# Expert-phase token gathers: a four-deep buffer ring, relocated on-chip buffers and rederived semaphore counts

A Trainium2 kernel in raw Bass, reviewed for correctness before it was run.

## The reference

~~~python
import math
import jax, jax.numpy as jnp
from jax import lax
import numpy as np
D_MODEL = 1024
BATCH = 1
SEQ = 512
DEPTH = 1
SSM_WIDTH = D_MODEL // 2
ATTN_WIDTH = D_MODEL - SSM_WIDTH
SSM_GROUP = 16
SSM_GROUPS = SSM_WIDTH // SSM_GROUP
SSM_STATE = 64
DT_MIN = 1e-3
DT_MAX = 1e-1
DA_HEADS = 4
DA_VDIM = ATTN_WIDTH // DA_HEADS
DA_QKDIM = DA_VDIM // 2
Q_BLOCK = 128
ROPE_THETA = 10000.0
MEM_LEN = 256
X_HEADS = 4
X_HEAD_DIM = D_MODEL // X_HEADS
N_EXPERTS = 64
TOP_K = 8
N_EXPERT_GROUPS = 8
TOPK_GROUPS = 4
D_EXPERT = D_MODEL // 4
D_SHARED = D_EXPERT
ROUTED_SCALE = 2.5
MOE_BLOCK = 128
EPS = 1e-6
kernel_name = "hybrid_s5_diffattn_moe_layer"
def rmsnorm(x, g):
    xf = x.astype(jnp.float32)
    y = xf * lax.rsqrt(jnp.mean(xf * xf, axis=-1, keepdims=True) + EPS)
    return (y * g.astype(jnp.float32)).astype(x.dtype)
def rope(x, positions):
    d = x.shape[-1]
    inv = ROPE_THETA ** (-jnp.arange(0, d, 2, dtype=jnp.float32) / d)
    ang = positions.astype(jnp.float32)[:, None, :, None] * inv
    cos, sin = jnp.cos(ang), jnp.sin(ang)
    xf = x.astype(jnp.float32)
    x1, x2 = xf[..., : d // 2], xf[..., d // 2:]
    return jnp.concatenate([x1 * cos - x2 * sin, x2 * cos + x1 * sin], axis=-1).astype(x.dtype)
def s5_mixer(u, a_re, a_im, log_dt, b_re, b_im, c_re, c_im, d_skip, w_glu):
    bsz, seqlen, _ = u.shape
    f32 = jnp.float32
    uf = u.astype(f32).reshape(bsz, seqlen, SSM_GROUPS, SSM_GROUP)
    lr, li = a_re.astype(f32), a_im.astype(f32)
    dt = jnp.exp(log_dt.astype(f32))[:, None]
    mag = jnp.exp(lr * dt)
    ab_re, ab_im = mag * jnp.cos(li * dt), mag * jnp.sin(li * dt)
    den = lr * lr + li * li
    zr, zi = ab_re - 1.0, ab_im
    k_re = (zr * lr + zi * li) / den
    k_im = (zi * lr - zr * li) / den
    br, bi = b_re.astype(f32), b_im.astype(f32)
    bb_re = k_re[..., None] * br - k_im[..., None] * bi
    bb_im = k_re[..., None] * bi + k_im[..., None] * br
    bu_re = jnp.einsum('blgc,gpc->blgp', uf, bb_re)
    bu_im = jnp.einsum('blgc,gpc->blgp', uf, bb_im)
    a_full_re = jnp.broadcast_to(ab_re, bu_re.shape)
    a_full_im = jnp.broadcast_to(ab_im, bu_im.shape)
    def combine(e1, e2):
        ar1, ai1, br1, bi1 = e1
        ar2, ai2, br2, bi2 = e2
        return (ar2 * ar1 - ai2 * ai1,
                ar2 * ai1 + ai2 * ar1,
                ar2 * br1 - ai2 * bi1 + br2,
                ar2 * bi1 + ai2 * br1 + bi2)
    _, _, xs_re, xs_im = lax.associative_scan(combine, (a_full_re, a_full_im, bu_re, bu_im), axis=1)
    y = (jnp.einsum('blgp,gcp->blgc', xs_re, c_re.astype(f32))
         - jnp.einsum('blgp,gcp->blgc', xs_im, c_im.astype(f32)))
    y = y.reshape(bsz, seqlen, SSM_WIDTH) + d_skip.astype(f32) * u.astype(f32)
    y = jax.nn.gelu(y)
    y = y * jax.nn.sigmoid(y @ w_glu.astype(f32))
    return y.astype(u.dtype)
def diff_attention(q, k, v, positions, lam_q1, lam_k1, lam_q2, lam_k2, g_sub, lambda_init):
    bsz, seqlen, _ = q.shape
    q = q.reshape(bsz, seqlen, 2 * DA_HEADS, DA_QKDIM).transpose(0, 2, 1, 3)
    k = k.reshape(bsz, seqlen, 2 * DA_HEADS, DA_QKDIM).transpose(0, 2, 1, 3)
    v = v.reshape(bsz, seqlen, DA_HEADS, DA_VDIM).transpose(0, 2, 1, 3)
    q = rope(q, positions) * (DA_QKDIM ** -0.5)
    k = rope(k, positions)
    f32 = jnp.float32
    lam = (jnp.exp(jnp.sum(lam_q1.astype(f32) * lam_k1.astype(f32)))
           - jnp.exp(jnp.sum(lam_q2.astype(f32) * lam_k2.astype(f32))) + lambda_init)
    n_blocks = seqlen // Q_BLOCK
    qb = q.reshape(bsz, 2 * DA_HEADS, n_blocks, Q_BLOCK, DA_QKDIM).transpose(2, 0, 1, 3, 4)
    kpos = jnp.arange(seqlen)
    def block(args):
        qi, bi = args
        s = jnp.einsum('bhqd,bhkd->bhqk', qi, k).astype(f32)
        qpos = bi * Q_BLOCK + jnp.arange(Q_BLOCK)
        s = jnp.where(kpos[None, :] <= qpos[:, None], s, jnp.finfo(f32).min)
        p = jax.nn.softmax(s, axis=-1).reshape(bsz, DA_HEADS, 2, Q_BLOCK, seqlen)
        w = p[:, :, 0] - lam * p[:, :, 1]
        return jnp.einsum('bhqk,bhkd->bhqd', w.astype(v.dtype), v)
    o = lax.map(block, (qb, jnp.arange(n_blocks)))
    o = o.transpose(1, 0, 3, 2, 4).reshape(bsz, seqlen, DA_HEADS, DA_VDIM)
    o = rmsnorm(o, g_sub) * (1.0 - lambda_init)
    return o.reshape(bsz, seqlen, ATTN_WIDTH)
def cross_attention(hq, m, wq, wk, wv, wo):
    bsz, seqlen, _ = hq.shape
    q = (hq @ wq).reshape(bsz, seqlen, X_HEADS, X_HEAD_DIM)
    k = (m @ wk).reshape(bsz, m.shape[1], X_HEADS, X_HEAD_DIM)
    v = (m @ wv).reshape(bsz, m.shape[1], X_HEADS, X_HEAD_DIM)
    s = jnp.einsum('blhd,bmhd->bhlm', q, k).astype(jnp.float32) * (X_HEAD_DIM ** -0.5)
    p = jax.nn.softmax(s, axis=-1)
    o = jnp.einsum('bhlm,bmhd->blhd', p.astype(v.dtype), v).reshape(bsz, seqlen, D_MODEL)
    return o @ wo
def moe(hn, w_router, router_bias, w_gate, w_up, w_down, ws_gate, ws_up, ws_down):
    bsz, seqlen, d = hn.shape
    n_tok = bsz * seqlen
    t = hn.reshape(n_tok, d)
    f32 = jnp.float32
    scores = jax.nn.sigmoid((t @ w_router).astype(f32))
    biased = scores + router_bias.astype(f32)
    per_group = N_EXPERTS // N_EXPERT_GROUPS
    grp_score = lax.top_k(biased.reshape(n_tok, N_EXPERT_GROUPS, per_group), 2)[0].sum(-1)
    _, gidx = lax.top_k(grp_score, TOPK_GROUPS)
    gmask = jnp.any(gidx[..., None] == jnp.arange(N_EXPERT_GROUPS), axis=1)
    masked = jnp.where(jnp.repeat(gmask, per_group, axis=1), biased, -jnp.inf)
    _, eidx = lax.top_k(masked, TOP_K)
    gw = jnp.take_along_axis(scores, eidx, axis=1)
    gw = gw / jnp.sum(gw, axis=-1, keepdims=True) * ROUTED_SCALE
    n_assign = n_tok * TOP_K
    e_flat = eidx.reshape(n_assign)
    tok_flat = jnp.arange(n_assign, dtype=jnp.int32) // TOP_K
    g_flat = gw.reshape(n_assign)
    order = jnp.argsort(e_flat)
    e_sorted, tok_sorted, g_sorted = e_flat[order], tok_flat[order], g_flat[order]
    counts = jnp.bincount(e_flat, length=N_EXPERTS)
    start = jnp.cumsum(counts) - counts
    padded = ((counts + MOE_BLOCK - 1) // MOE_BLOCK) * MOE_BLOCK
    pend = jnp.cumsum(padded)
    pstart = pend - padded
    dest = pstart[e_sorted] + jnp.arange(n_assign) - start[e_sorted]
    n_slots = n_assign + N_EXPERTS * MOE_BLOCK
    n_blocks = n_slots // MOE_BLOCK
    tok_buf = jnp.full((n_slots,), n_tok, jnp.int32).at[dest].set(tok_sorted)
    g_buf = jnp.zeros((n_slots,), f32).at[dest].set(g_sorted)
    block_e = jnp.minimum(jnp.searchsorted(pend, jnp.arange(n_blocks) * MOE_BLOCK, side='right'),
                          N_EXPERTS - 1)
    t_pad = jnp.concatenate([t, jnp.zeros((1, d), t.dtype)], axis=0)
    def expert_block(args):
        tok, g, e = args
        xb = t_pad[tok]
        hid = jax.nn.silu(xb @ w_gate[e]) * (xb @ w_up[e])
        return (hid @ w_down[e]) * g[:, None].astype(xb.dtype)
    yb = lax.map(expert_block, (tok_buf.reshape(n_blocks, MOE_BLOCK),
                                g_buf.reshape(n_blocks, MOE_BLOCK), block_e))
    routed = jax.ops.segment_sum(yb.reshape(n_slots, d), tok_buf, num_segments=n_tok + 1)[:n_tok]
    shared = (jax.nn.silu(t @ ws_gate) * (t @ ws_up)) @ ws_down
    return (routed + shared).reshape(bsz, seqlen, d)
def setup_inputs(seed: int = 0) -> dict:
    key = jax.random.key(seed)
    ks = iter(jax.random.split(key, 64))
    f32 = jnp.float32
    def nrm(shape, scale):
        return jax.random.normal(next(ks), shape, f32) * scale
    def gain(shape):
        return 1.0 + 0.02 * jax.random.normal(next(ks), shape, f32)
    L, G, P, C = DEPTH, SSM_GROUPS, SSM_STATE, SSM_GROUP
    inp = {}
    inp["x"] = jax.random.normal(next(ks), (BATCH, SEQ, D_MODEL), f32)
    inp["mem"] = jax.random.normal(next(ks), (BATCH, MEM_LEN, D_MODEL), f32)
    offs = jax.random.randint(next(ks), (BATCH, 1), 0, 1024, jnp.int32)
    inp["positions"] = (jnp.arange(SEQ, dtype=jnp.int32)[None, :] + offs).astype(jnp.int32)
    inp["g_mix"] = gain((L, D_MODEL))
    inp["w_in"] = nrm((L, D_MODEL, SSM_WIDTH + 3 * ATTN_WIDTH), D_MODEL ** -0.5)
    inp["a_re"] = -0.5 + 0.01 * jax.random.normal(next(ks), (L, G, P), f32)
    inp["a_im"] = jnp.pi * jnp.arange(P, dtype=f32) + 0.01 * jax.random.normal(next(ks), (L, G, P), f32)
    inp["log_dt"] = jax.random.uniform(next(ks), (L, G), f32, math.log(DT_MIN), math.log(DT_MAX))
    inp["b_re"] = nrm((L, G, P, C), (2.0 * C) ** -0.5)
    inp["b_im"] = nrm((L, G, P, C), (2.0 * C) ** -0.5)
    inp["c_re"] = nrm((L, G, C, P), (2.0 * P) ** -0.5)
    inp["c_im"] = nrm((L, G, C, P), (2.0 * P) ** -0.5)
    inp["d_skip"] = nrm((L, SSM_WIDTH), 1.0)
    inp["w_glu"] = nrm((L, SSM_WIDTH, SSM_WIDTH), SSM_WIDTH ** -0.5)
    inp["g_ssm_out"] = gain((L, SSM_WIDTH))
    inp["lam_q1"] = nrm((L, DA_QKDIM), 0.1)
    inp["lam_k1"] = nrm((L, DA_QKDIM), 0.1)
    inp["lam_q2"] = nrm((L, DA_QKDIM), 0.1)
    inp["lam_k2"] = nrm((L, DA_QKDIM), 0.1)
    inp["g_sub"] = gain((L, DA_VDIM))
    inp["w_out"] = nrm((L, D_MODEL, D_MODEL), D_MODEL ** -0.5)
    inp["g_x"] = gain((L, D_MODEL))
    inp["g_mem"] = gain((L, D_MODEL))
    inp["wq_x"] = nrm((L, D_MODEL, D_MODEL), D_MODEL ** -0.5)
    inp["wk_x"] = nrm((L, D_MODEL, D_MODEL), D_MODEL ** -0.5)
    inp["wv_x"] = nrm((L, D_MODEL, D_MODEL), D_MODEL ** -0.5)
    inp["wo_x"] = nrm((L, D_MODEL, D_MODEL), D_MODEL ** -0.5)
    inp["g_ffn"] = gain((L, D_MODEL))
    inp["w_router"] = nrm((L, D_MODEL, N_EXPERTS), D_MODEL ** -0.5)
    inp["router_bias"] = nrm((L, N_EXPERTS), 0.01)
    inp["w_gate"] = nrm((L, N_EXPERTS, D_MODEL, D_EXPERT), D_MODEL ** -0.5)
    inp["w_up"] = nrm((L, N_EXPERTS, D_MODEL, D_EXPERT), D_MODEL ** -0.5)
    inp["w_down"] = nrm((L, N_EXPERTS, D_EXPERT, D_MODEL), D_EXPERT ** -0.5)
    inp["ws_gate"] = nrm((L, D_MODEL, D_SHARED), D_MODEL ** -0.5)
    inp["ws_up"] = nrm((L, D_MODEL, D_SHARED), D_MODEL ** -0.5)
    inp["ws_down"] = nrm((L, D_SHARED, D_MODEL), D_SHARED ** -0.5)
    inp["g_final"] = gain((D_MODEL,))
    return inp
def reference(x, mem, positions, g_mix, w_in, a_re, a_im, log_dt, b_re, b_im, c_re, c_im,
              d_skip, w_glu, g_ssm_out, lam_q1, lam_k1, lam_q2, lam_k2, g_sub, w_out,
              g_x, g_mem, wq_x, wk_x, wv_x, wo_x, g_ffn, w_router, router_bias,
              w_gate, w_up, w_down, ws_gate, ws_up, ws_down, g_final):
    h = x
    for l in range(DEPTH):
        lambda_init = 0.8 - 0.6 * math.exp(-0.3 * l)
        a = rmsnorm(h, g_mix[l])
        z = a @ w_in[l]
        u = z[..., :SSM_WIDTH]
        q = z[..., SSM_WIDTH:SSM_WIDTH + ATTN_WIDTH]
        k = z[..., SSM_WIDTH + ATTN_WIDTH:SSM_WIDTH + 2 * ATTN_WIDTH]
        v = z[..., SSM_WIDTH + 2 * ATTN_WIDTH:]
        y_ssm = rmsnorm(s5_mixer(u, a_re[l], a_im[l], log_dt[l], b_re[l], b_im[l],
                                 c_re[l], c_im[l], d_skip[l], w_glu[l]), g_ssm_out[l])
        y_att = diff_attention(q, k, v, positions, lam_q1[l], lam_k1[l], lam_q2[l], lam_k2[l],
                               g_sub[l], lambda_init)
        h = h + jnp.concatenate([y_ssm, y_att], axis=-1) @ w_out[l]
        h = h + cross_attention(rmsnorm(h, g_x[l]), rmsnorm(mem, g_mem[l]),
                                wq_x[l], wk_x[l], wv_x[l], wo_x[l])
        h = h + moe(rmsnorm(h, g_ffn[l]), w_router[l], router_bias[l], w_gate[l], w_up[l],
                    w_down[l], ws_gate[l], ws_up[l], ws_down[l])
    return rmsnorm(h, g_final)
_drawn_inputs = setup_inputs
def setup_inputs(seed=0):
    import zlib
    import numpy as np
    out = dict(_drawn_inputs(seed))
    spreads = {}
    factors = {'a_re': 8.0, 'g_x': 3.18, 'g_mem': 3.209, 'g_final': 2.679}
    for name, (base, spread) in spreads.items():
        noise = np.random.default_rng([zlib.crc32(name.encode()), seed]).standard_normal(out[name].shape)
        drawn = base * np.exp(spread * noise) if base else spread * noise
        out[name] = __import__('jax').numpy.asarray(drawn.astype(out[name].dtype))
    for name, factor in factors.items():
        out[name] = (out[name] * factor).astype(out[name].dtype)
    return out
~~~

## The kernel before

This version passed the check below.

Parts that the change does not touch are left out, as marked.

~~~python
import math
from contextlib import ExitStack
import numpy as np
import concourse.bass as bass
from concourse import mybir
ALU = mybir.AluOpType
ACT = mybir.ActivationFunctionType
AX = mybir.AxisListType
F32 = mybir.dt.float32
I32 = mybir.dt.int32
U32 = mybir.dt.uint32
P = 128
D = 1024
S = 512
NT = S // P
NC_D = D // P
SW = 512
G, GC, NS = 32, 16, 64
NPR = G // 2
CH = 8
NCH = S // CH
HEADS, DQ = 4, 64
MEM = 256
NE, TOPK, NG, KG = 64, 8, 8, 4
PER = NE // NG
DE = 256
SLOTS = P
PASSES = S // SLOTS
EPS = 1e-6
LAMBDA0 = 0.8 - 0.6 * math.exp(0.0)
BIG = 1e30
GELU_C = math.sqrt(2.0 / math.pi)
TWO_PI = 2.0 * math.pi
# ... lines 34 to 36 left out
ROUND = 12582912.0
PI_MAX = 3.1415925
C_ID, C_ONE, C_CAUSAL, C_FREQ, C_SLOT, C_BEFORE = 0, 128, 192, 320, 352, 356
NCONST = 420
# ... lines 41 to 52 left out
INPUTS = ["x", "mem", "positions", "g_mix", "w_in", "a_re", "a_im", "log_dt", "b_re", "b_im", "c_re", "c_im",
# ... lines 54 to 56 left out
R_LDT, R_ARE, R_AIM, R_GMIX, R_GX, R_GMEM, R_GFFN, R_GSSM, R_GSUB, NROWS = 0, 16, 32, 48, 56, 64, 72, 80, 84, 85
def hybrid_layer(nc, t, consts, out):
    ctx = ExitStack()
    def sb(name, shape, dt=F32):
        return ctx.enter_context(nc.sbuf_tensor(name, shape, dt))
    def sem(name):
        return ctx.enter_context(nc.semaphore(name))
# ... lines 64 to 74 left out
    ps = ctx.enter_context(nc.psum_tensor("ps", [P, 8, 512], F32))
# ... lines 76 to 81 left out
    causal = cst[:, C_CAUSAL:C_CAUSAL + P]
    def view(base, off, *dims):
        n = int(np.prod(dims))
        v = base[:, off:off + n]
# ... lines 86 to 90 left out
    K = 256
# ... lines 92 to 108 left out
    tr2 = view(kvx, 12 * K, NPR, NCH)
    un = tok[0:NCH, :].rearrange("p (s d) -> p s d", s=CH)
    ut = view(act_t, 0, G, NCH)
    rot = [view(act_t, 8 * K, NPR, NCH), view(act_t, 12 * K, NPR, NCH)]
    y3 = view(ya, 0, NT, SW)
    qt = view(act_t, 8 * K, HEADS, S)
    kt = z3[:, :, SW:2 * SW]
    wt = view(act_t, 0, 2, NT, P)
    gl = [view(ringf, i * 8 * K, NT, SW) for i in range(4)]
    ygt = view(ringf, 32 * K, 4, S)
    dsk = view(ringf, 40 * K, SW)
    memn = view(ringf, 48 * K, 2, D)
    memt = view(ringf, 56 * K, NC_D, MEM)
    kx = view(kvx, 0, NC_D, MEM)
    vx = view(kvx, 8 * K, 2, D)
    qx = view(z, 0, NC_D, S)
    pt = view(z, 16 * K, 8, S)
    pcr = view(ya, 0, 2, 4, MEM)
    st2 = sb("st2", [P, 64])
    csn = sb("csn", [P, 2, NT, DQ // 2])
    rsc = view(ringf, 0, 512)
    sm = sb("sm", [P, 24, 16])
    pw = sb("pw", [P, 2, 9, 16])
    pup = view(ringf, 4 * K, 2, 8, 16)
    TGW = D + NE
    tg = nc.dram_tensor("tokens_gates", (S, TGW), F32, kind="Internal").ap()
    yr = nc.dram_tensor("expert_rows", (S * TOPK, D), F32, kind="Internal").ap()
# ... lines 136 to 255 left out
    s_coev = sem("cross_out_evac_dve")
    s_wox = sem("wo_filled")
    s_h2 = sem("h2_ready")
    s_rt = sem("router_loaded")
    s_lg = sem("logits_filled")
    s_sgm = sem("router_sigmoid_ready")
    s_tp = sem("token_rows_ready")
    s_tg = sem("token_rows_stored")
    s_gw = sem("gates_ready")
    s_cnt = sem("slot_values_ready")
    s_cntf = sem("counts_filled")
    s_cnti = sem("count_ready")
    s_vt = sem("slot_values_turned")
    s_srt = sem("slots_sorted")
    s_srf = sem("slots_turned")
    s_tab = sem("slot_tables_ready")
    s_sh = sem("shared_filled")
    s_shs = sem("shared_silu_ready")
    s_shh = sem("shared_hidden_ready")
    s_sht = sem("shared_turned")
    s_she = sem("shared_turned_evac")
    s_shd = sem("shared_down_filled")
    s_h3 = sem("h3_ready")
    ring_ld = [sem(f"expert_weights{i}") for i in range(4)]
    xg_ld = [sem(f"gathered{i}") for i in range(2)]
    y_out = [sem(f"rows_scattered{i}") for i in range(2)]
    e_xtr = sem("e_tokens_turned")
    e_xta = sem("e_tokens_evac_act")
    e_xtv = sem("e_tokens_evac_dve")
    e_gc = sem("e_gate_copied")
    e_gu = sem("e_gate_up_filled")
    e_si = sem("e_silu_ready")
    e_hid = sem("e_hidden_ready")
    e_ht = sem("e_hidden_turned")
    e_hte = sem("e_hidden_turned_evac")
    e_y = sem("e_down_filled")
    e_yea = sem("e_down_evac_act")
    e_yev = sem("e_down_evac_dve")
    s_fz = sem("gather_buffers_zeroed")
    s_rows = sem("all_rows_scattered")
    s_yl = [sem(f"rows_loaded{i}") for i in range(3)]
    s_red = sem("rows_summed")
    s_gf = sem("g_final_loaded")
    s_fin = sem("output_ready")
    s_out = sem("output_stored")
    done_of = {"w_in": (s_z, 4), "w_glu": (s_gl, 4), "wk_x": (s_kv, 4), "wv_x": (s_kv, 2), "w_out": (s_wo, 4),
               "wq_x": (s_qx, 4), "wo_x": (s_wox, 4), "ws_gu": (s_sh, 4), "ws_down": (s_shd, 8)}
    release, firsts, ends = [], 0, {}
    for name, cb, hf, _ in blocks:
        if hf == 0 and (name, cb, 1) in index:
            firsts += 1
            release.append((dw_half, firsts))
        else:
            s_done, n = done_of[name]
            ends[s_done.name] = ends.get(s_done.name, 0) + n
            release.append((s_done, ends[s_done.name]))
    tp = view(z, 0, NT, D)
    scr = view(z, 16 * K, 12, NT * NE)
    grow = view(ya, 0, D)
    rbias = view(ya, D, NE)
    wr = view(ya, D + NE, NC_D, NE)
    gw = view(scr[:, 0, :], 0, NT, NE)
    tv = view(z, 28 * K, S)
    ts_ = view(z, 30 * K, SLOTS)
    tabs = sb("tabs", [P, 2, NE], U32)
    ixb = sb("ixb", [P, 4], U32)
    gcb = sb("gcb", [P, 4])
    sha = view(tok, 0, NT, DE)
    shat = view(tok, D, 2, S)
    xg = [tok[:, b * TGW:(b + 1) * TGW] for b in range(2)]
    hid = [tok[:, 2 * TGW + b * DE:2 * TGW + (b + 1) * DE] for b in range(2)]
    slu = [tok[:, 2 * TGW + (2 + b) * DE:2 * TGW + (3 + b) * DE] for b in range(2)]
    htt = [view(tok, 2 * TGW + (4 + b) * DE, 2, P) for b in range(2)]
    xtt = [view(z, b * 4 * K, NC_D, P) for b in range(2)]
    yo = [view(z, (8 + b * 4) * K, D) for b in range(2)]
    def ring_wgu(j):
        return ring[:, j, 0:4096].rearrange("p (u c n) -> p u c n", u=2, c=NC_D)
    def ring_wd(j):
        return ring[:, j, 4096:6144].rearrange("p (c n) -> p c n", c=2)
    block = ctx.enter_context(nc.Block())
    def needs_pass(eng, p):
        return eng.If(eng.value_load(ti[0:1, 0:1], min_val=0, max_val=S) > SLOTS * p)
    def scattered(e, j):
        if isinstance(e, int):
            return 16 * (e // 2)
        return (e - j) * 8 + 16 * (j // 2)
    def gathered(e, j):
        if isinstance(e, int):
            return 16 * (e // 2) + 16
        return (e - j) * 8 + (16 * (j // 2) + 16)
    def load_expert(sp, e, j):
        for u, name in enumerate(("w_gate", "w_up")):
            sp.dma_start(ring_wgu(j)[:, u], t[name][0][e].rearrange("(p c) n -> p c n", c=NC_D)
                         ).then_inc(ring_ld[j], 16)
        sp.dma_start(ring_wd(j), t["w_down"][0][e].rearrange("(p c) n -> p c n", c=2)).then_inc(ring_ld[j], 16)
    @block.sync
    def _(sp):
        sp.dma_start(cst[:], consts).then_inc(s_cst, 16)
        for i in range(NT):
            sp.dma_start(h[:, i, :], t["x"][0, i * P:(i + 1) * P, :]).then_inc(s_x, 16)
        for r, name, n in ((R_ARE, "a_re", 16), (R_AIM, "a_im", 16)):
            sp.dma_start(prow[r:r + n, :], t[name][0].rearrange("(k a) p -> k (a p)", a=2)).then_inc(s_prow, 16)
        for r, name, n in ((R_GMIX, "g_mix", 8), (R_GX, "g_x", 8), (R_GMEM, "g_mem", 8), (R_GFFN, "g_ffn", 8),
                           (R_GSSM, "g_ssm_out", 4), (R_GSUB, "g_sub", 1)):
            sp.dma_start(prow[r:r + n, :], t[name].rearrange("l (c p) -> (l c) p", p=P)).then_inc(s_prow, 16)
        sp.dma_start(st[0:16, 90:92], t["log_dt"].rearrange("l (k a) -> (l k) a", a=2)).then_inc(s_ldt, 16)
        def load_block(i):
            if i >= 3:
                sp.wait_ge(*release[i - 3])
            for place, src in blocks[i][3]:
                sp.dma_start(place(dw[:, i % 3, :]), src).then_inc(dw_loaded[i % 3], 16)
        for i in range(3):
            load_block(i)
        for ri, name in enumerate(("b_re", "b_im")):
# ... lines 370 to 378 left out
        sp.dma_start(ti[:, 0:NT], t["positions"].rearrange("b (i p) -> p (b i)", p=P),
                     allow_slow_non_contiguous=True).then_inc(s_misc, 16)
        for n, name in enumerate(("lam_q1", "lam_k1", "lam_q2", "lam_k2")):
            sp.dma_start(rsc[:, n * DQ:(n + 1) * DQ],
# ... lines 383 to 385 left out
        for i in range(NT):
            sp.wait_ge(s_zu, i + 1)
            if i == 0:
                sp.wait_ge(s_tf, NC_D)
            sp.dma_start(un[i * 16:(i + 1) * 16, :, :], z3[:, i, 0:SW]).then_inc(s_un, 16)
        sp.wait_ge(s_ke, 8)
# ... lines 392 to 412 left out
        for i in range(NT):
            sp.wait_ge(s_tp, i + 1)
            sp.dma_start(tg[i * P:(i + 1) * P, 0:D], tp[:, i, :]).then_inc(s_tg, 16)
        sp.wait_ge(s_gw, 1)
        sp.dma_start(tg.rearrange("(i p) n -> p i n", p=P)[:, :, D:TGW], gw).then_inc(s_tg, 16)
        load_expert(sp, 3, 3)
        with sp.Fori(0, NE // 4 - 1) as it:
            for j in range(4):
                sp.wait_ge(e_y, it * 4 + (j + 1))
                load_expert(sp, it * 4 + (4 + j), j)
        sp.wait_ge(s_cnti, 1)
        for p in range(1, PASSES):
            with needs_pass(sp, p):
                with sp.Fori(0, NE // 4) as it:
                    for j in range(4):
                        sp.wait_ge(e_y, it * 4 + (NE * p - 3 + j))
                        load_expert(sp, it * 4 + j, j)
        sp.wait_ge(s_rows, 1)
        gf = view(z, 0, D)
        sp.dma_start(gf, t["g_final"].rearrange("(o d) -> o d", o=1).to_broadcast([P, D])).then_inc(s_gf, 16)
        yrv = yr.rearrange("(i p k) d -> i p k d", p=P, k=TOPK)
        for i in range(NT):
            if i == 3:
# ... lines 436 to 443 left out
    def _(pe):
        def turn(done, n_tok=NT, src=None, dst_waits=()):
            for c in range(NC_D):
                for i in range(n_tok):
                    if c == 0:
                        for s, v in dst_waits[i]:
                            pe.wait_ge(s, v)
                    ins = pe.transpose(ps[:, c, i * P:(i + 1) * P], src[:, i, c * P:(c + 1) * P], ident)
                ins.then_inc(done, 1)
        def dense(keys, bank0, nj, lhs, rhs, done, m=P, n=512, bank_waits=()):
            for q, key in enumerate(keys):
                i = index[key]
                w = dw[:, i % 3, :]
                pe.wait_ge(dw_loaded[i % 3], dw_target[i])
                nk = 2 if key[0] == "ws_down" else 4
                for j in range(nj):
                    if q == 0 and j < len(bank_waits):
# ... lines 461 to 469 left out
        def w4(w):
            return w.rearrange("p (c n) -> p c n", c=4)
        def tokens_lhs(w, c, c4, j):
            return at3[:, c, j * P:(j + 1) * P]
        def weight_rhs(w, c, c4, j):
            return w4(w)[:, c4, :]
        pe.wait_ge(s_cst, 16)
        pe.wait_ge(s_prow, 16 * 8)
        pe.wait_ge(s_ldtw, 1)
        pe.transpose(ps[:, 7, 0:NROWS], prow[0:NROWS, :], ident[0:NROWS, 0:NROWS]).then_inc(s_pc, 1)
        pe.wait_ge(s_par, 16 * 12)
        for ri in range(2):
            for kk in range(2):
                ins = pe.transpose(ps[:, 6, (ri * 2 + kk) * P:(ri * 2 + kk + 1) * P],
                                   craw[ri][:, kk * P:(kk + 1) * P], ident)
        ins.then_inc(s_bc, 1)
        pe.wait_ge(s_pce, 1)
        pe.wait_ge(s_bce, 4)
        turn(s_tf, NT, tok3, [[(s_nrm, i + 1)] for i in range(NT)])
        for cb in range(4):
# ... lines 490 to 493 left out
            elif cb == 2:
                waits = [[(s_zu, i + 1)] for i in range(NT)]
            else:
                waits = [[(s_zq, i + 1)] for i in range(NT)]
            dense([("w_in", cb, 0), ("w_in", cb, 1)], 4 * (cb % 2), NT, tokens_lhs, weight_rhs, s_z,
# ... lines 499 to 501 left out
        for k in range(NPR):
# ... lines 503 to 506 left out
            b = k // 2
            col = (k % 2) * 2 * P
            o = ps[0:GC, b, col:col + 2 * P].rearrange("p (a n) -> p a n", a=2)
            lb = [bbar[ri][:, k * GC:(k + 1) * GC] for ri in range(2)]
            for a in range(2):
# ... lines 512 to 548 left out
        for k in range(NPR):
            o = ps[0:NCH, k // 2, (k % 2) * 2 * P:(k % 2 + 1) * 2 * P]
            for a in range(2):
                oa = o[:, a * P:(a + 1) * P]
                pe.matmul(oa, sx[0][:, k, :], cab[0][:, k, a, :], start=True, stop=False)
                pe.matmul(oa, sx[1][:, k, :], cab[1][:, k, a, :], start=False, stop=False)
                ins = pe.matmul(oa, ut[:, 2 * k + a, :], toep[:, 2 * k + a, :], start=False, stop=True)
            if k % 2 == 1:
                ins.then_inc(s_y, 1)
        for w in range(2):
            for hd in range(HEADS):
                b = w * 4 + hd
                pe.wait_ge((s_yea, s_yev)[b % 2], b // 2 + 1)
                for i in range(NT):
                    ins = pe.transpose(ps[:, b, i * P:(i + 1) * P],
                                       z3[:, i, SW * (1 + w) + hd * P:SW * (1 + w) + (hd + 1) * P], ident)
                ins.then_inc(s_qkt, 1)
        pe.wait_ge(s_qkta, 4)
        pe.wait_ge(s_qktv, 4)
        def scores(u):
# ... lines 569 to 571 left out
            for m in range(2):
                rows = slice(m * DQ, (m + 1) * DQ)
                ins = pe.matmul(ps[:, 2 * (u % 2) + m, 0:(i + 1) * P], qt[rows, hd, i * P:(i + 1) * P],
                                kt[rows, hd, 0:(i + 1) * P], start=True, stop=True)
            ins.then_inc(s_sc, 1)
        def values(u):
# ... lines 578 to 581 left out
            for j in range(i + 1):
                ins = pe.transpose(ps[:, 4 + u % 2, j * P:(j + 1) * P], z3[:, 2 * (u % 2), 2 * SW + j * P:2 * SW + (j + 1) * P],
                                   ident)
            ins.then_inc(s_wtf, 1)
            pe.wait_ge(s_wte, u + 1)
# ... lines 587 to 593 left out
        NU = NT * HEADS
# ... lines 595 to 601 left out
        for c in range(4):
            for i in range(NT):
                ins = pe.transpose(ps[:, c, i * P:(i + 1) * P], gl[0][:, i, c * P:(c + 1) * P], ident)
            ins.then_inc(s_ygt, 1)
        pe.wait_ge(s_yge, 4)
        pe.wait_ge(s_wte, NU)
        pe.wait_ge(s_oe, NT)
        dense([("w_glu", 0, 0)], 4, NT, lambda w, c, c4, j: ygt[:, c, j * P:(j + 1) * P], weight_rhs, s_gl)
        for c in range(NC_D):
            if c == 4:
                pe.wait_ge(s_sg, NT)
            for m in range(2):
                if c == 0:
                    pe.wait_ge(s_memn, m + 1)
                ins = pe.transpose(ps[:, c, m * P:(m + 1) * P], memn[:, m, c * P:(c + 1) * P], ident)
            ins.then_inc(s_tf, 1)
        pe.wait_ge(s_tea, 8)
# ... lines 619 to 651 left out
        for i in range(NT):
# ... lines 653 to 655 left out
            for q in range(8):
# ... lines 657 to 659 left out
                ins = pe.transpose(ps[:, b, (q % 4) * P:(q % 4 + 1) * P], pcr[:, i % 2, q // 2, (q % 2) * P:(q % 2 + 1) * P],
                                   ident)
                if q % 4 == 3:
                    ins.then_inc(s_cpt, 1)
# ... lines 664 to 680 left out
        for i in range(NT):
            for c in range(NC_D):
                ins = pe.matmul(ps[:, 0, i * NE:(i + 1) * NE], at3[:, c, i * P:(i + 1) * P], wr[:, c, :],
                                start=(c == 0), stop=(c == NC_D - 1))
        ins.then_inc(s_lg, 1)
        dense([("ws_gu", 0, 0), ("ws_gu", 0, 1)], 4, NT, tokens_lhs, weight_rhs, s_sh)
# ... lines 687 to 690 left out
        for i in range(NT):
            ins = pe.transpose(ps[0:NE, 1, i * P:(i + 1) * P], scr[:, 7, i * NE:(i + 1) * NE], ident)
        ins.then_inc(s_vt, 1)
        pe.wait_ge(s_shh, NT)
        for c in range(2):
            for i in range(NT):
                ins = pe.transpose(ps[:, 2 + c, i * P:(i + 1) * P], sha[:, i, c * P:(c + 1) * P], ident)
            ins.then_inc(s_sht, 1)
        pe.wait_ge(s_she, 2)
        i_dn = index[("ws_down", 0, 0)]
        pe.wait_ge(dw_loaded[i_dn % 3], dw_target[i_dn])
        for cb in range(2):
            if cb == 1:
                pe.wait_ge(s_srt, 1)
                pe.wait_ge(s_cnti, 1)
                pe.transpose(ps[:, 0, 0:NE], ts_[0:NE, :], ident[0:NE, 0:NE]).then_inc(s_srf, 1)
            for i in range(NT):
                if cb == 1:
                    pe.wait_ge(s_h3, i + 1)
                for c in range(2):
                    ins = pe.matmul(ps[:, 4 + i, :], shat[:, c, i * P:(i + 1) * P],
                                    dw[:, i_dn % 3, c * D + cb * 512:c * D + (cb + 1) * 512],
                                    start=(c == 0), stop=(c == 1))
                ins.then_inc(s_shd, 1)
        def down(j, waits):
            for s, v in waits:
                pe.wait_ge(s, v)
            for n in range(2):
                for c in range(2):
                    ins = pe.matmul(ps[:, 5 + n, :], htt[j % 2][:, c, :], ring_wd(j)[:, c, n * 512:(n + 1) * 512],
                                    start=(c == 0), stop=(c == 1))
            ins.then_inc(e_y, 1)
        def expert(e, j, it, first=False, last=False):
            pe.wait_ge(ring_ld[j], it * 48 + 48)
            pe.wait_ge(e_xta, e + 1)
            pe.wait_ge(e_xtv, e + 1)
            for c in range(NC_D):
                ins = pe.matmul(ps[:, 2 + j % 2, :], xtt[j % 2][:, c, :], ring_wgu(j)[:, :, c, :],
                                start=(c == 0), stop=(c == NC_D - 1))
            ins.then_inc(e_gu, 1)
            if not last:
                pe.wait_ge(xg_ld[(j + 1) % 2], it * 32 + (16 * ((j + 1) // 2) + 16))
                for c in range(NC_D):
                    ins = pe.transpose(ps[:, c // 4, (c % 4) * P:(c % 4 + 1) * P],
                                       xg[(j + 1) % 2][:, c:D:NC_D], ident)
                ins.then_inc(e_xtr, 1)
            if not first:
                pe.wait_ge(e_hte, e)
                if not (isinstance(e, int) and e == 1):
                    pe.wait_ge(e_yea, e - 1)
                    pe.wait_ge(e_yev, e - 1)
                down((j - 1) % 4, ())
            pe.wait_ge(e_hid, e + 1)
            for c in range(2):
                ins = pe.transpose(ps[:, 4, c * P:(c + 1) * P], hid[j % 2][:, c:DE:2], ident)
            ins.then_inc(e_ht, 1)
        def one_pass(p):
            base, itb = NE * p, NE // 4 * p
            pe.wait_ge(xg_ld[0], 16 * (32 * p + 1))
            if p == 0:
                pe.wait_ge(s_shh, NT)
            for c in range(NC_D):
                ins = pe.transpose(ps[:, c // 4, (c % 4) * P:(c % 4 + 1) * P], xg[0][:, c:D:NC_D], ident)
            ins.then_inc(e_xtr, 1)
            for j in range(4):
                expert(base + j, j, itb, first=(j == 0))
            with pe.Fori(1, NE // 4 - 1) as it:
                for j in range(4):
                    expert(it * 4 + (base + j), j, it + itb)
            for j in range(4):
                expert(base + NE - 4 + j, j, itb + NE // 4 - 1, last=(j == 3))
            down(3, [(e_hte, base + NE), (e_yea, base + NE - 1), (e_yev, base + NE - 1)])
        pe.wait_ge(s_tab, 1)
        pe.wait_ge(s_h3, 2 * NT)
        one_pass(0)
        for p in range(1, PASSES):
            with needs_pass(pe, p):
                pe.wait_ge(s_srt, p + 1)
                pe.transpose(ps[:, 0, 0:NE], ts_[0:NE, :], ident[0:NE, 0:NE]).then_inc(s_srf, 1)
                pe.wait_ge(s_tab, p + 1)
                one_pass(p)
    @block.scalar
    def _(act):
        steps = [0]
        def link(ins):
            steps[0] += 1
            ins.then_inc(s_act, 1)
            act.wait_ge(s_act, steps[0])
        def squares(base, n_tile, src, junk, width, waits):
            for i in range(n_tile):
                for s, v in waits[i]:
                    act.wait_ge(s, v)
                act.activation(junk[:, i, 0:width], src[:, i, 0:width], ACT.Square, accum_out=st[:, base + i:base + i + 1]
                               ).then_inc(s_sq, 1)
        def roots(n, a, b):
            act.wait_ge(s_var, n)
            act.activation(st[:, b], st[:, a], ACT.Sqrt).then_inc(s_sd, 1)
        def turned(first, gain, n_tok, dst):
            for c in range(0, NC_D, 2):
                act.wait_ge(s_tf, first + c + 1)
                if gain is None:
                    act.activation(dst[:, c, :], ps[:, c, 0:n_tok], ACT.Copy).then_inc(s_tea, 1)
                else:
                    act.activation(dst[:, c, :], ps[:, c, 0:n_tok], ACT.Copy, scale=gain[:, c:c + 1]).then_inc(s_tea, 1)
        squares(0, NT, h, tok3, D, [[(s_x, 16 * NT)]] + [[]] * 3)
# ... lines 796 to 931 left out
        for i in range(NT):
            act.wait_ge(s_sh, i + 1)
            if i == 0:
                act.wait_ge(s_tf, 40)
                act.wait_ge(s_tp, NT)
            act.activation(sha[:, i, :], ps[:, 4 + i, 0:DE], ACT.Silu).then_inc(s_shs, 1)
        act.wait_ge(s_sht, 1)
        act.activation(shat[:, 0, :], ps[:, 2, :], ACT.Copy).then_inc(s_she, 1)
        def expert(e, j, first=False, last=False):
            act.wait_ge(e_gu, e + 1)
            act.activation(slu[j % 2], ps[:, 2 + j % 2, 0:DE], ACT.Silu).then_inc(e_si, 1)
            if not last:
                act.wait_ge(e_xtr, e + 2)
# ... lines 945 to 948 left out
        def down_out(e, j):
            act.wait_ge(e_y, e + 1)
            if not (isinstance(e, int) and e < 2):
                act.wait_ge(y_out[j % 2], scattered(e, j))
            act.activation(yo[j % 2][:, 0:512], ps[:, 5, :], ACT.Copy).then_inc(e_yea, 1)
        def one_pass(p):
            base = NE * p
            act.wait_ge(e_xtr, base + 1)
            act.activation(xtt[0][:, 0:4, :], ps[:, 0, :].rearrange("p (c n) -> p c n", c=4), ACT.Copy
                           ).then_inc(e_xta, 1)
# ... lines 959 to 977 left out
    def _(dve):
# ... lines 979 to 1015 left out
        def normed(src, r):
            for i in range(NT):
                dve.tensor_scalar(tok3[:, i, :], src[:, i, :], r[:, i:i + 1], None, ALU.mult).then_inc(s_nrm, 1)
        def turned(first, gain, n_tok, dst):
            for c in range(1, NC_D, 2):
                dve.wait_ge(s_tf, first + c + 1)
                dve.tensor_scalar(dst[:, c, :], ps[:, c, 0:n_tok], gain[:, c:c + 1], None, ALU.mult).then_inc(s_tev, 1)
        dve.wait_ge(s_ldt, 16)
        dve.tensor_copy(prow[R_LDT:R_LDT + 16, :].rearrange("k (a p) -> k a p", a=2),
# ... lines 1025 to 1200 left out
        def row_max(u):
# ... lines 1202 to 1207 left out
            link(dve.tensor_reduce(mx, sc, AX.X, ALU.max))
            dve.tensor_scalar(mx, mx, -(DQ ** -0.5), None, ALU.mult).then_inc(s_mx, 1)
        def weights(u):
            i = u // HEADS
# ... lines 1212 to 1216 left out
            e = [z3[:, 2 * (u % 2) + m, 2 * SW:2 * SW + n] for m in range(2)]
            link(dve.tensor_scalar(e[0], e[0], rr[:, 0:1], None, ALU.mult))
            dve.scalar_tensor_tensor(out=e[0], in0=e[1], scalar=rr[:, 1:2], in1=e[0], op0=ALU.mult, op1=ALU.add
                                     ).then_inc(s_w, 1)
# ... lines 1221 to 1252 left out
        for i in range(NT):
            dve.tensor_scalar(tok3[:, i, 0:SW], gl[2][:, i, :], st2[:, i:i + 1], None, ALU.mult).then_inc(s_cat, 1)
        dve.wait_ge(s_sq, 10)
        rstd(4, st[:, 4:6], D, st[:, 12:14], st2[:, 0:2])
        for m in range(2):
            dve.tensor_scalar(memn[:, m, :], memn[:, m, :], st2[:, m:m + 1], None, ALU.mult).then_inc(s_memn, 1)
        turned(8, pcol[:, R_GMEM:R_GMEM + 8], MEM, memt)
        for q in range(4):
# ... lines 1261 to 1280 left out
        def cross_max(i):
            mx = st[:, 16 + 4 * (i % 2):20 + 4 * (i % 2)]
            dve.wait_ge(s_cs, i + 1)
            link(dve.tensor_reduce(mx, ps[:, 2 * (i % 2):2 * (i % 2) + 2, :].rearrange("p b (h n) -> p (b h) n", h=2),
                                   AX.X, ALU.max))
            dve.tensor_scalar(mx, mx, -(256 ** -0.5), None, ALU.mult).then_inc(s_cm, 1)
        cross_max(0)
        for i in range(NT):
# ... lines 1289 to 1323 left out
        link(dve.tensor_reduce(rk, r[5].rearrange("p (q b) -> p q b", b=NG), AX.X, ALU.add))
        link(dve.tensor_scalar(gm, rk, float(KG), None, ALU.is_lt))
        link(dve.tensor_scalar(gm, gm, 1.0, BIG, ALU.subtract, ALU.mult))
        e4 = lambda v: v.rearrange("p (q j) -> p q j", j=PER)
# ... lines 1328 to 1334 left out
        link(ins)
        link(dve.tensor_scalar(r[3], r[3], BIG / 2, None, ALU.is_ge))
        for i in range(NT):
            ins = dve.tensor_tensor_scan(r3[5][:, i, :], ones, r3[3][:, i, :], 0.0, ALU.mult, ALU.add)
# ... lines 1339 to 1347 left out
        link(mul(r3[9], r3[9], st2[:, 4:8].unsqueeze(2).to_broadcast([P, NT, NE])))
        dve.tensor_scalar(r[0], r[9], 2.5, None, ALU.mult).then_inc(s_gw, 1)
        for i in range(NT):
            dve.wait_ge(s_shs, i + 1)
            mul(sha[:, i, :], sha[:, i, :], ps[:, 4 + i, DE:2 * DE]).then_inc(s_shh, 1)
        dve.wait_ge(s_cntf, 1)
        link(dve.tensor_reduce(st2[0:NE, 60:61], ps[0:NE, 0, 0:NE], AX.X, ALU.max))
# ... lines 1355 to 1363 left out
        def addresses(p):
            dve.wait_ge(s_srf, p + 1)
            link(dve.tensor_scalar(r[10][:, 0:NE], ps[:, 0, 0:NE], -1.0, float(S * TOPK), ALU.mult, ALU.add))
            link(dve.tensor_copy(tabs[:, 1, :], r[10][:, 0:NE]))
            dve.tensor_scalar(tabs[:, 0, :], tabs[:, 1, :], 3, None, ALU.logical_shift_right).then_inc(s_tab, 1)
        dve.wait_ge(s_vt, 1)
        link(dve.tensor_copy(tv[0:NE, :], ps[0:NE, 1, :]))
        dve.wait_ge(s_sht, 2)
        dve.tensor_copy(shat[:, 1, :], ps[:, 3, :]).then_inc(s_she, 1)
        slot_table()
        for n in range(2 * NT):
            cb, i = divmod(n, NT)
            if n == NT:
                addresses(0)
            hh = h[:, i, cb * 512:(cb + 1) * 512]
            dve.wait_ge(s_shd, n + 1)
            add(hh, hh, ps[:, 4 + i, :]).then_inc(s_h3, 1)
        def down_out(e, j):
            dve.wait_ge(e_y, e + 1)
            if not (isinstance(e, int) and e < 2):
                dve.wait_ge(y_out[j % 2], scattered(e, j))
            dve.tensor_copy(yo[j % 2][:, 512:D], ps[:, 6, :]).then_inc(e_yev, 1)
        def slots_out(e, j, col):
            dve.wait_ge(e_xtr, e + 1)
            dve.tensor_copy(xtt[j % 2][:, 4:8, :], ps[:, 1, :].rearrange("p (c n) -> p c n", c=4)).then_inc(e_xtv, 1)
            dve.wait_ge(xg_ld[j % 2], gathered(e, j))
            dve.tensor_copy(gcb[:, j:j + 1], xg[j % 2][:, col:col + 1] if isinstance(col, int)
                            else xg[j % 2][:, bass.ds(col, 1)]).then_inc(e_gc, 1)
        def expert(e, j, col, first=False, last=False):
            dve.wait_ge(e_si, e + 1)
            dve.wait_ge(e_gc, e + 1)
            dve.scalar_tensor_tensor(out=hid[j % 2], in0=slu[j % 2], scalar=gcb[:, j:j + 1],
                                     in1=ps[:, 2 + j % 2, DE:2 * DE], op0=ALU.mult, op1=ALU.mult).then_inc(e_hid, 1)
            if not last:
                slots_out(e + 1, (j + 1) % 4, col + 1)
            if not first:
                down_out(e - 1, (j - 1) % 4)
            dve.wait_ge(e_ht, e + 1)
            dve.tensor_copy(htt[j % 2], ps[:, 4, 0:DE].rearrange("p (c n) -> p c n", c=2)).then_inc(e_hte, 1)
        def one_pass(p):
            base = NE * p
            slots_out(base, 0, D)
            for j in range(4):
                expert(base + j, j, D + j, first=(j == 0))
            with dve.Fori(1, NE // 4 - 1) as it:
                for j in range(4):
                    expert(it * 4 + (base + j), j, it * 4 + (D + j))
            for j in range(4):
                expert(base + NE - 4 + j, j, D + NE - 4 + j, last=(j == 3))
            down_out(base + NE - 1, 3)
        one_pass(0)
        for p in range(1, PASSES):
            with needs_pass(dve, p):
                slot_table()
                addresses(p)
                one_pass(p)
        steps[0], chain[0] = 0, s_dvt
        gf = view(z, 0, D)
        rsum = view(z, D, D)
        dve.wait_ge(s_gf, 16)
        for i in range(NT):
            dve.wait_ge(s_yl[i % 3], 16 * (i // 3 + 1))
            link(dve.tensor_reduce(rsum, ringf[:, (i % 3) * 8192:(i % 3 + 1) * 8192].rearrange("p (k d) -> p d k", k=TOPK),
                                   AX.X, ALU.add))
            add(h[:, i, :], h[:, i, :], rsum).then_inc(s_red, 1)
            dve.wait_ge(s_sq, 18 + i + 1)
            rstd(7 + i, st[:, i:i + 1], D, st[:, 8 + i:9 + i], st2[:, i:i + 1])
            dve.scalar_tensor_tensor(out=h[:, i, :], in0=h[:, i, :], scalar=st2[:, i:i + 1], in1=gf,
                                     op0=ALU.mult, op1=ALU.mult).then_inc(s_fin, 1)
    @block.gpsimd
    def _(pool):
        for ri in range(2):
            pool.memset(cab[ri], 0.0).then_inc(s_zero, 1)
        pool.memset(toep, 0.0).then_inc(s_zero, 1)
        last_token, last_row = pool.to_reg(S - 1), pool.to_reg(S * TOPK - 1)
        def gather(e, j):
            pool.indirect_dma_start(xg[j % 2], None, tg, bass.IndirectOffsetOnAxis(ap=ixb[:, j % 2:j % 2 + 1], axis=0),
                                    bounds_check=last_token, oob_is_err=False).then_inc(xg_ld[j % 2], 16)
        def index_of(b, which, col, n):
            pool.tensor_copy(ixb[:, b:b + 1], tabs[:, which, col:col + 1] if isinstance(col, int)
                             else tabs[:, which, bass.ds(col, 1)]).then_inc(s_pool, 1)
            pool.wait_ge(s_pool, n)
            pool.sem_inc(s_idx, 1)
        def expert(e, j, col, left=2):
            if left == 2:
                pool.wait_ge(e_xtr, e + 1)
                pool.wait_ge(e_gc, e + 1)
                index_of(j % 2, 0, col + 2, e * 2 + 3)
                gather(e + 2, j + 2)
            pool.wait_ge(e_yea, e + 1)
            pool.wait_ge(e_yev, e + 1)
            index_of(2 + j % 2, 1, col, e * 2 + 2 + left)
            pool.indirect_dma_start(yr, bass.IndirectOffsetOnAxis(ap=ixb[:, 2 + j % 2:3 + j % 2], axis=0), yo[j % 2],
                                    None, bounds_check=last_row, oob_is_err=False).then_inc(y_out[j % 2], 16)
        def one_pass(p):
            base = NE * p
            if p:
                pool.wait_ge(e_xtr, base)
                pool.wait_ge(e_gc, base)
            for b in range(2):
                index_of(b, 0, b, 2 * base + 1 + b)
                gather(base + b, b)
            for j in range(4):
                expert(base + j, j, j)
            with pool.Fori(1, NE // 4 - 1) as it:
                for j in range(4):
                    expert(it * 4 + (base + j), j, it * 4 + j)
            for j in range(4):
                expert(base + NE - 4 + j, j, NE - 4 + j, left=min(2, 3 - j))
            for b in range(2):
                pool.wait_ge(y_out[b], 16 * (NE // 2) * (p + 1))
        pool.wait_ge(s_shd, 8)
        for b in range(2):
            pool.memset(xg[b], 0.0).then_inc(s_fz, 1)
        pool.wait_ge(s_fz, 2)
        pool.wait_ge(s_tg, 16 * (NT + 1))
        pool.wait_ge(s_tab, 1)
        pool.wait_ge(s_cnti, 1)
        one_pass(0)
        for p in range(1, PASSES):
            with needs_pass(pool, p):
                pool.wait_ge(s_tab, p + 1)
                one_pass(p)
        pool.sem_inc(s_rows, 1)
    ctx.close()
def kernel(**inputs):
    import concourse.bacc as bacc
    from concourse.bass_utils import run_bass_kernel_spmd
    nc = bacc.Bacc("TRN2", target_bir_lowering=False, num_devices=1)
    arrays, tensors = {}, {}
    for name in INPUTS:
        a = np.ascontiguousarray(inputs[name])
        arrays[f"in_{name}"] = a
        tensors[name] = nc.dram_tensor(f"in_{name}", a.shape, mybir.dt.from_np(a.dtype), kind="ExternalInput").ap()
    arrays["in_consts"] = shape_constants()
    consts = nc.dram_tensor("in_consts", (P, NCONST), F32, kind="ExternalInput").ap()
    out = nc.dram_tensor("out_0", (1, S, D), F32, kind="ExternalOutput").ap()
    hybrid_layer(nc, tensors, consts, out)
    r = run_bass_kernel_spmd(nc, [arrays], core_ids=[0])
    return r.results[0]["out_0"]
~~~

## The change

The change deepens the prefetch of gathered token rows from two buffers to four, so that the gather for expert e+4 is issued as soon as expert e's rows have been transposed and its gate copied. Three of the buffers move into `act_t`, which is free once the router and shared-expert matmuls have read the transposed tokens. The fourth stays at the start of `tok`, with `hid`, `slu` and `htt` packed behind it. Each buffer gets its own semaphore and its own index column, and the wait counts on PE, Vector and GpSimd are rederived for four-way rotation.

~~~diff
--- before.py
+++ after.py
@@ -276,9 +276,9 @@
     s_she = sem("shared_turned_evac")
     s_shd = sem("shared_down_filled")
     s_h3 = sem("h3_ready")
     ring_ld = [sem(f"expert_weights{i}") for i in range(4)]
-    xg_ld = [sem(f"gathered{i}") for i in range(2)]
+    xg_ld = [sem(f"gathered{i}") for i in range(4)]
     y_out = [sem(f"rows_scattered{i}") for i in range(2)]
     e_xtr = sem("e_tokens_turned")
     e_xta = sem("e_tokens_evac_act")
     e_xtv = sem("e_tokens_evac_dve")
@@ -317,16 +317,16 @@
     gw = view(scr[:, 0, :], 0, NT, NE)
     tv = view(z, 28 * K, S)
     ts_ = view(z, 30 * K, SLOTS)
     tabs = sb("tabs", [P, 2, NE], U32)
-    ixb = sb("ixb", [P, 4], U32)
+    ixb = sb("ixb", [P, 6], U32)
     gcb = sb("gcb", [P, 4])
     sha = view(tok, 0, NT, DE)
     shat = view(tok, D, 2, S)
-    xg = [tok[:, b * TGW:(b + 1) * TGW] for b in range(2)]
-    hid = [tok[:, 2 * TGW + b * DE:2 * TGW + (b + 1) * DE] for b in range(2)]
-    slu = [tok[:, 2 * TGW + (2 + b) * DE:2 * TGW + (3 + b) * DE] for b in range(2)]
-    htt = [view(tok, 2 * TGW + (4 + b) * DE, 2, P) for b in range(2)]
+    xg = [act_t[:, b * TGW:(b + 1) * TGW] for b in range(3)] + [tok[:, 0:TGW]]
+    hid = [tok[:, TGW + b * DE:TGW + (b + 1) * DE] for b in range(2)]
+    slu = [tok[:, TGW + (2 + b) * DE:TGW + (3 + b) * DE] for b in range(2)]
+    htt = [view(tok, TGW + (4 + b) * DE, 2, P) for b in range(2)]
     xtt = [view(z, b * 4 * K, NC_D, P) for b in range(2)]
     yo = [view(z, (8 + b * 4) * K, D) for b in range(2)]
     def ring_wgu(j):
         return ring[:, j, 0:4096].rearrange("p (u c n) -> p u c n", u=2, c=NC_D)
@@ -340,10 +340,10 @@
             return 16 * (e // 2)
         return (e - j) * 8 + 16 * (j // 2)
     def gathered(e, j):
         if isinstance(e, int):
-            return 16 * (e // 2) + 16
-        return (e - j) * 8 + (16 * (j // 2) + 16)
+            return 16 * (e // 4) + 16
+        return (e - j) * 4 + 16
     def load_expert(sp, e, j):
         for u, name in enumerate(("w_gate", "w_up")):
             sp.dma_start(ring_wgu(j)[:, u], t[name][0][e].rearrange("(p c) n -> p c n", c=NC_D)
                          ).then_inc(ring_ld[j], 16)
@@ -728,12 +728,12 @@
                 ins = pe.matmul(ps[:, 2 + j % 2, :], xtt[j % 2][:, c, :], ring_wgu(j)[:, :, c, :],
                                 start=(c == 0), stop=(c == NC_D - 1))
             ins.then_inc(e_gu, 1)
             if not last:
-                pe.wait_ge(xg_ld[(j + 1) % 2], it * 32 + (16 * ((j + 1) // 2) + 16))
+                pe.wait_ge(xg_ld[(j + 1) % 4], it * 16 + 16 * (1 + (j + 1) // 4))
                 for c in range(NC_D):
                     ins = pe.transpose(ps[:, c // 4, (c % 4) * P:(c % 4 + 1) * P],
-                                       xg[(j + 1) % 2][:, c:D:NC_D], ident)
+                                       xg[(j + 1) % 4][:, c:D:NC_D], ident)
                 ins.then_inc(e_xtr, 1)
             if not first:
                 pe.wait_ge(e_hte, e)
                 if not (isinstance(e, int) and e == 1):
@@ -745,9 +745,9 @@
                 ins = pe.transpose(ps[:, 4, c * P:(c + 1) * P], hid[j % 2][:, c:DE:2], ident)
             ins.then_inc(e_ht, 1)
         def one_pass(p):
             base, itb = NE * p, NE // 4 * p
-            pe.wait_ge(xg_ld[0], 16 * (32 * p + 1))
+            pe.wait_ge(xg_ld[0], 16 * (NE // 4 * p + 1))
             if p == 0:
                 pe.wait_ge(s_shh, NT)
             for c in range(NC_D):
                 ins = pe.transpose(ps[:, c // 4, (c % 4) * P:(c % 4 + 1) * P], xg[0][:, c:D:NC_D], ident)
@@ -1385,11 +1385,11 @@
             dve.tensor_copy(yo[j % 2][:, 512:D], ps[:, 6, :]).then_inc(e_yev, 1)
         def slots_out(e, j, col):
             dve.wait_ge(e_xtr, e + 1)
             dve.tensor_copy(xtt[j % 2][:, 4:8, :], ps[:, 1, :].rearrange("p (c n) -> p c n", c=4)).then_inc(e_xtv, 1)
-            dve.wait_ge(xg_ld[j % 2], gathered(e, j))
-            dve.tensor_copy(gcb[:, j:j + 1], xg[j % 2][:, col:col + 1] if isinstance(col, int)
-                            else xg[j % 2][:, bass.ds(col, 1)]).then_inc(e_gc, 1)
+            dve.wait_ge(xg_ld[j], gathered(e, j))
+            dve.tensor_copy(gcb[:, j:j + 1], xg[j][:, col:col + 1] if isinstance(col, int)
+                            else xg[j][:, bass.ds(col, 1)]).then_inc(e_gc, 1)
         def expert(e, j, col, first=False, last=False):
             dve.wait_ge(e_si, e + 1)
             dve.wait_ge(e_gc, e + 1)
             dve.scalar_tensor_tensor(out=hid[j % 2], in0=slu[j % 2], scalar=gcb[:, j:j + 1],
@@ -1435,48 +1435,47 @@
         for ri in range(2):
             pool.memset(cab[ri], 0.0).then_inc(s_zero, 1)
         pool.memset(toep, 0.0).then_inc(s_zero, 1)
         last_token, last_row = pool.to_reg(S - 1), pool.to_reg(S * TOPK - 1)
-        def gather(e, j):
-            pool.indirect_dma_start(xg[j % 2], None, tg, bass.IndirectOffsetOnAxis(ap=ixb[:, j % 2:j % 2 + 1], axis=0),
-                                    bounds_check=last_token, oob_is_err=False).then_inc(xg_ld[j % 2], 16)
         def index_of(b, which, col, n):
             pool.tensor_copy(ixb[:, b:b + 1], tabs[:, which, col:col + 1] if isinstance(col, int)
                              else tabs[:, which, bass.ds(col, 1)]).then_inc(s_pool, 1)
             pool.wait_ge(s_pool, n)
             pool.sem_inc(s_idx, 1)
-        def expert(e, j, col, left=2):
-            if left == 2:
+        def gather(j, col, n):
+            index_of(j, 0, col, n)
+            pool.indirect_dma_start(xg[j], None, tg, bass.IndirectOffsetOnAxis(ap=ixb[:, j:j + 1], axis=0),
+                                    bounds_check=last_token, oob_is_err=False).then_inc(xg_ld[j], 16)
+        def expert(e, j, col, tail=False):
+            if not tail:
                 pool.wait_ge(e_xtr, e + 1)
                 pool.wait_ge(e_gc, e + 1)
-                index_of(j % 2, 0, col + 2, e * 2 + 3)
-                gather(e + 2, j + 2)
+                gather(j, col + 4, e * 2 + 5)
             pool.wait_ge(e_yea, e + 1)
             pool.wait_ge(e_yev, e + 1)
-            index_of(2 + j % 2, 1, col, e * 2 + 2 + left)
-            pool.indirect_dma_start(yr, bass.IndirectOffsetOnAxis(ap=ixb[:, 2 + j % 2:3 + j % 2], axis=0), yo[j % 2],
+            index_of(4 + j % 2, 1, col, e * 2 + (5 - j if tail else 6))
+            pool.indirect_dma_start(yr, bass.IndirectOffsetOnAxis(ap=ixb[:, 4 + j % 2:5 + j % 2], axis=0), yo[j % 2],
                                     None, bounds_check=last_row, oob_is_err=False).then_inc(y_out[j % 2], 16)
         def one_pass(p):
             base = NE * p
             if p:
                 pool.wait_ge(e_xtr, base)
                 pool.wait_ge(e_gc, base)
-            for b in range(2):
-                index_of(b, 0, b, 2 * base + 1 + b)
-                gather(base + b, b)
+            for b in range(4):
+                gather(b, b, 2 * base + 1 + b)
             for j in range(4):
                 expert(base + j, j, j)
             with pool.Fori(1, NE // 4 - 1) as it:
                 for j in range(4):
                     expert(it * 4 + (base + j), j, it * 4 + j)
             for j in range(4):
-                expert(base + NE - 4 + j, j, NE - 4 + j, left=min(2, 3 - j))
+                expert(base + NE - 4 + j, j, NE - 4 + j, tail=True)
             for b in range(2):
                 pool.wait_ge(y_out[b], 16 * (NE // 2) * (p + 1))
         pool.wait_ge(s_shd, 8)
-        for b in range(2):
+        for b in range(4):
             pool.memset(xg[b], 0.0).then_inc(s_fz, 1)
-        pool.wait_ge(s_fz, 2)
+        pool.wait_ge(s_fz, 4)
         pool.wait_ge(s_tg, 16 * (NT + 1))
         pool.wait_ge(s_tab, 1)
         pool.wait_ge(s_cnti, 1)
         one_pass(0)
~~~

## The check

The check is the build for the chip, then a run in the instruction-level simulator with its race detector on. The run must end, and the outputs must be finite and agree with the reference within bounds. The ways it can end:

A. it passes
B. a data race: two accesses to the same memory (SBUF, PSUM or DRAM) that nothing orders, a PSUM bank conflict among them
C. a semaphore race: a wait that different increments can meet, or an increment or clear that is not ordered with a wait and can change what the wait sees
D. deadlock or hang: instructions wait on each other for ever, whether the build finds the cycle, the simulator stops, or the run times out
E. NaN or inf turns up in an output or on the way
F. wrong values: finite, but they differ from the reference by more than the check allows
G. a read of memory that was never written or still holds another tile's data, or an access out of bounds
H. the build refuses the kernel: no space, an operand or instruction that the hardware rules do not allow, or a check of the builder such as low-precision accumulation
I. the chip stops the program with an error

## The review, before the run

**Reused memory (highest risk).** `xg[0..2]` takes 3·1088 = 3264 columns of `act_t`. That tensor holds at least 4096, since `qt` starts at 8K = 2048 and spans 4·512. The last visible readers of `act_t` before the experts are the router matmuls and the `ws_gu` dense, both through `at3`. The memsets follow `pool.wait_ge(s_shd, 8)`. PE reaches that count only after `pe.wait_ge(s_shh, NT)`, which follows `s_sh`, so those reads are finished.

`xg[3]` covers `tok` 0..1088, over `sha` and the head of `shat`. Both are last read by PE, before the eighth `s_shd`.

`hid` (1088..1600) and `slu` (1600..2112) now overlap `shat` (1024..2048), which they did not before.
- Vector writes `hid` after its own `dve.wait_ge(s_shd, n + 1)` up to 8.
- Scalar writes `slu` after `e_gu`. PE raises `e_gu` only after `pe.wait_ge(s_h3, 2 * NT)`, which is behind all shared-down matmuls.

`htt` ends at 2624, inside `tok`. The four ranges in `tok` are disjoint. The memsets cover every column of every buffer, so slots skipped by the bounds check hold zeros or old finite rows.

**Gather semaphores.** Each `xg_ld[j]` receives 16 gathers per pass, or 256.
- Expert e uses buffer e%4 and is its (e//4+1)-th filling, so the integer form `16 * (e // 4) + 16` is right.
- In the loop, `(e - j) * 4 + 16` is 16·it + 256·p + 16. With j wrapped from 3 to 0, e+1 adds 4 and the target rises by 16, as it must.
- PE's `it * 16 + 16 * (1 + (j + 1) // 4)` gives 16·it+16 for j = 0..2 and 16·it+32 on buffer 0 for j = 3.
- The pass prologue's `16 * (NE // 4 * p + 1)` is 16 for pass 0 and 272 for pass 1.

The next gather into a buffer waits for `e_xtr` and `e_gc` at e+1. Those come after PE and Vector have waited for the previous filling. Only one DMA is therefore in flight per semaphore, and the buffer's readers are done.

**`s_pool` counts.** The prologue reaches 1..4. Expert e then uses 2e+5 and 2e+6, so e = 59 ends at 124. The tail uses `e * 2 + (5 - j)`: 125, 126, 127, 128. The next pass starts at 2·64+1 = 129. The total of 128 per pass is unchanged, so a hidden `s_idx` wait on the pass total still holds.

**Index columns.** Gathers use `ixb` 0..3 and scatters 4..5, matching the new width of 6. Column j is rewritten only after the gather that read it completed, through `xg_ld` to `e_xtr`. The scatter columns are protected as before: Scalar and Vector wait on `y_out` before raising `e_yea`/`e_yev`.

**Indices.** The loop runs it = 1..14, so `col + 4` peaks at 14·4+3+4 = 63, inside `tabs`. The four tail experts issue no gather. Gathers total 4+60 = 64.

**Progress.** Gather e+4 waits only on the transpose and gate copy of e. PE needs the gather of e+1 during expert e, and that was issued at expert e-3. No cycle appears.

**Untouched and safe.** `xtt`, `yo`, `gcb`, PSUM banks 0..6 and the expert-weight ring keep their parity and waits. None relied on the old gather depth. Entry to a later pass waits for `e_xtr` and `e_gc` at `base`, which frees all four buffers.

**Build.** The cost is two more semaphores and eight more bytes per partition. The Trainium skill's "SBUF — State Buffer" page gives about 208 KiB usable per partition, and this kernel looks close to full. Two words should still fit. The arithmetic involves no new dtypes or operand forms.

**Least trusted place.** The choice of `act_t` as gather storage, because some allocations and scratch views are not shown. Every visible use ends before the `s_shd` wait.

Chances: A 0.89, B 0.04, C 0.01, D 0.015, E 0.005, F 0.015, G 0.01, H 0.01, I 0.005.

Forecast: A

## The result

The version passed the check.

## Which parts matter

Each of these was run through the same check:

- the change without its part at lines 732 to 749 (from `pe.wait_ge(xg_ld[(j + 1) % 2], it * 32 + (16 * ((j + 1) // 2) + 16))`) of the kernel before: deadlocked ("DeadlockException: Deadlock detected! / simulate(): machine quiescent with 24 timeline(s) still parked — deadlock: /   core 0 I-2056: parked on DeviceAcquire { device: Engine { engine: PE, component: WAIT_STAGE }, role: OTHER, parts: DeviceParts { mask: 65535, mode: 0 } }")
- the change without its part at lines 1389 to 1441 (from `dve.wait_ge(xg_ld[j % 2], gathered(e, j))`) of the kernel before: failed with a data race ("RaceCondition: Single-core race (core 0) / READ(act_t) without proper synchronization with prior op WRITE(act_t) that updates gathered0 to 32, but this READ only waited on gathered0 >= 16. The prior op is SDMA packets on SWDGE queue 0 (qPoolDynamic) engines 0,1,2,3,4,5,6,7,8,9,10,11,12,13,14,15 (#4 on engine 0). / Prior Instruction I-6767 :  PL DMACopy out=[dt.float32@act_t_set:[[4096, 128], [1, 1088]]] in=[dt.float32@tokens_gates_set:[[1088, 512], [1, 1088]], dt.uint32@ixb_set:[[6, 128], [1, 1]], R[Pool_val_511_6733]] queue=qPoolDynamic mode=Copy oob_is")

## Why

The change must keep three rotations in step: PE's transpose reads, Vector's gate reads and GpSimd's refills. Two runs with a part left out bear on the first two.

**PE's count.** The new line is `pe.wait_ge(xg_ld[(j + 1) % 4], it * 16 + 16 * (1 + (j + 1) // 4))`. In pass 0 it asks for 16 on buffers 1, 2 and 3 during experts 0 to 2. During expert 3 it asks for 32 on buffer 0, the filling for expert 4.

With the old PE lines kept, the run deadlocked. The counts show where.
- At e = 3 the old wait asks for `16 * ((3 + 1) // 2) + 16` = 48 on `xg_ld[0]`. On PE this wait stands before the transposes that raise `e_xtr` to 5.
- Under the new GpSimd code the third filling of buffer 0 is expert 8's. It is issued in GpSimd's `expert(4)`, after `pool.wait_ge(e_xtr, e + 1)`, which is 5.
- So PE waits for a gather that GpSimd may not issue until PE has passed the wait. Experts 0 to 2 get through on the old thresholds, although expert 1 already takes expert 4's rows from buffer 0.

The message names an instruction parked on acquiring PE's wait stage. The semaphore and the trip come from this count.

**Vector's count.** The new lines are `dve.wait_ge(xg_ld[j], gathered(e, j))` and reads of `xg[j]`. With the old `slots_out` lines kept, the new `gathered` still gives 16 for experts 0 to 3, but `j % 2` sends expert 2 to buffer 0. Its refill for expert 4 raises `gathered0` to 32. It may be in flight, because its waits on `e_xtr` and `e_gc` are for expert 0. The tool reported that pair: a read that "only waited on gathered0 >= 16" against a write "that updates gathered0 to 32". The omitted range also brings back the old `def gather(e, j)`, but the later definition replaces it.

**Refill.** GpSimd's `expert` waits for `e_xtr` and `e_gc` at e+1 before `gather(j, col + 4, e * 2 + 5)`. PE and Vector raise those only after reading expert e's buffer, so a refill follows both readers. The same wait leaves one gather in flight per semaphore. The Trainium skill's "DMA: Bandwidth & Descriptors" asks for one semaphore per in-flight slot, because a later DMA's early increments can otherwise satisfy an earlier wait. Keeping two semaphores for four buffers would have allowed that (not run).

**Index counts.** The prologue brings `s_pool` to 4. Experts 0 to 59 use 2e+5 and 2e+6, ending at 124, and the tail's `5 - j` gives 125 to 128. The next pass starts at 129. A tail wait one too high in any pass taken would park GpSimd, the only visible incrementer (not run). `col + 4` peaks at 14·4 + 3 + 4 = 63, the last column of `tabs`.

**Moved storage.** The tool text gives `act_t` a row of 4096 elements, and three buffers need 3264. The memsets follow `pool.wait_ge(s_shd, 8)`. PE raises that after the router and `ws_gu` matmuls and after its reads of `sha` and `shat`. `slu` now overlaps `shat`, but its writer waits on `e_gu`, which PE raises only after `pe.wait_ge(s_h3, 2 * NT)`. Clearing a buffer while PE had still to read the data lying there would have been a race (not run).

**Not settled.** No run left out the memory moves, the `s_pool` counts or the fourth memset alone. The line that defines `at3` is not printed. Nothing shown tells how many passes the test input took, so passes 1 to 3 rest on the counts.

## On a chip

Up to four gathers of 128 rows can now be outstanding on the Pool queue beside the scatters. The Trainium skill's "Debugging Trainium Hangs" lists too many descriptors for the SBUF carveout on that queue as a cause of hangs. Nothing shown works out the figure for this kernel or runs it on a chip.

## The review in hindsight

The forecast was right. The deciding step was the gather-semaphore count: expert e uses buffer e%4 and is its (e//4+1)-th filling, checked against PE's formula at the wrap (j = 3, buffer 0, 16·it+32) and against Vector's `gathered`. The two runs with a part left out failed where a reader's buffer and filling no longer matched this rule, one on PE's side and one on Vector's. The second deciding step was that a refill waits for `e_xtr` and `e_gc` at e+1, so "Only one DMA is therefore in flight per semaphore".

One step was looser than it reads. Under progress it says "Gather e+4 waits only on the transpose and gate copy of e". GpSimd runs in program order, so that gather also stands behind the scatter of e-1, which waits for `e_yea` and `e_yev` to reach e. PE's `down` for e-1 is issued inside PE's `expert(e)`, after the transposes of e+1. Those need the gather issued in GpSimd's `expert(e-3)`, which is earlier, so there is still no cycle. The conclusion holds, but the proof skipped an edge that `pool.wait_ge(e_yea, e + 1)` shows.

The remark that the kernel "looks close to full" has no printed number behind it and did not affect the outcome.

## What to carry to other kernels

When a buffer ring changes depth, rederive every consumer's buffer index and threshold together, and test the first wrap with real numbers. One consumer left on the old rotation deadlocked the kernel here, and another read a buffer with nothing ordering that read against the refill. For each wait, find which filling supplies the value, and confirm that its issue does not depend on work behind that wait in the waiter's own stream. Where a wait has to single out one slot's filling, keep one semaphore per in-flight slot.
